# Two-layer trunk: token mixer, cross-attention, dense FFN, then routed mixture of experts

A Trainium2 kernel in Tile, and a series of changes to it. Each change is traced through the code, then its result is given.

`Stream` fetches weight tiles into `rp` on the sync queue, `ahead` tiles deep, and splits each block not marked `full` into `hi` and `lo` parts with ACT and DVE, so that `mm3` can form a product from three matmuls. Two layers run a mixer and cross-attention; layer 0 ends in a dense SwiGLU and layer 1 in eight routed experts of seven 512-wide steps each. `moe_pass` gathers tokens into `xg` with one-hot matmuls, runs the experts, and scatters `y` back into `h`; a second pass under `tc.If` handles experts with more than 128 tokens. Small pieces of work wait in the list `later`, and `swiglu` pops one at each of four points in a step. Tile supplies the semaphores and gives each tile a slot at its first write, with 18 slots in `rp`, five in `mp` and eight banks in `pp`.

## The inputs

The reference program's inputs, by name, type and shape:

~~~text
x: float32 [1, 256, 1024]
mem: float32 [1, 256, 1024]
norm_mix_g: float32 [2, 1024]
w_in: float32 [2, 1024, 2368]
conv_a_w: float32 [2, 31, 384]
conv_a_b: float32 [2, 384]
ln_a_g: float32 [2, 384]
ln_a_b: float32 [2, 384]
conv_b_w: float32 [2, 3, 320]
ln_c_g: float32 [2, 320]
ln_c_b: float32 [2, 320]
gmlp_ws: float32 [2, 5, 128, 128]
gmlp_b: float32 [2, 5, 128]
mix_out_g: float32 [2, 1024]
w_mix_out: float32 [2, 1024, 1024]
norm_x_g: float32 [2, 1024]
norm_mem_g: float32 [2, 1024]
w_xq: float32 [2, 1024, 1024]
w_xkv: float32 [2, 1024, 2048]
w_xo: float32 [2, 1024, 1024]
norm_ffn_g: float32 [2, 1024]
ffn_w_gate: float32 [1, 1024, 2816]
ffn_w_up: float32 [1, 1024, 2816]
ffn_w_down: float32 [1, 2816, 1024]
moe_router: float32 [1, 1024, 8]
moe_w_gate: float32 [1, 8, 1024, 3584]
moe_w_up: float32 [1, 8, 1024, 3584]
moe_w_down: float32 [1, 8, 3584, 1024]
norm_final_g: float32 [1024]
~~~

## The kernel

This version passes the check below. Parts that the changes do not touch are left out, as marked.

~~~python
import contextlib
import numpy as np
import concourse.bass as bass
from concourse import mybir
F32 = mybir.dt.float32
F32R = mybir.dt.float32r
BF16 = mybir.dt.bfloat16
I32 = mybir.dt.int32
AF = mybir.ActivationFunctionType
OP = mybir.AluOpType
AX = mybir.AxisListType
P = 128
D = 1024
S = 256
NT = S // P
KC = D // P
AW, BW, CW = 384, 320, 320
AK, BK = 31, 3
HEADS = 4
FF = 2816
NE = 8
FE = 3584
EPS = 1e-6
RSQRT_SEED = 1597463007.0
C_MIX, C_X, C_MEM, C_FFN, C_OUT = 0, 8, 16, 24, 32
C_AW, C_AB, C_BW, C_GB = 40, 133, 136, 145
NCC = 150
KORD = [6, 7, 4, 5, 3, 0, 1, 2]
ORDER = ["6 b s k a k 6 k m g 9 k r k k t x 8 k 8 k v1000 v",
         "6 b s k a k 6 k m g 9 k r k k t 8 k v1000 v"]
TAPS = [(3, 3, 2), (3, 3, 2)]
SPL = [(j * 512, min(512, FF - j * 512)) for j in range((FF + 511) // 512)]
R_BUFS = 18
M_BUFS = 5
SPLIT_BUFS = 5
SPLIT_AHEAD = 3
SMALL_BUFS = 24
def trunk(tc, x, mem, wa, wb, wc, wl0, wk1, wl1, wff, wmoe, cc, tk, moec, ident_d, gfin, out):
    nc = tc.nc
    PE, ACT, DVE = nc.tensor, nc.scalar, nc.vector
    with contextlib.ExitStack() as c:
        c.enter_context(tc.manual_schedule())
        cp = c.enter_context(tc.tile_pool(name="cp", bufs=1))
        rp = c.enter_context(tc.tile_pool(name="rp", bufs=R_BUFS))
        mp = c.enter_context(tc.tile_pool(name="mp", bufs=M_BUFS))
        hp = c.enter_context(tc.tile_pool(name="hp", bufs=SPLIT_BUFS))
        sp = c.enter_context(tc.tile_pool(name="sp", bufs=SMALL_BUFS))
        pp = c.enter_context(tc.tile_pool(name="pp", bufs=8, space=bass.MemoryType.PSUM))
        n_ = [0]
        def nm(s):
            n_[0] += 1
            return f"{s}{n_[0]}"
        def R(shape, dt=F32, s="r"):
            return rp.tile(shape, dt, name=nm(s), tag="r")
        def M(shape, dt=F32, s="m"):
            return mp.tile(shape, dt, name=nm(s), tag="m")
        def T(shape, dt=F32):
            return sp.tile(shape, dt, name=nm("t"), tag="t")
        def mm(s="mm"):
            return pp.tile([P, 512], F32, name=nm(s), tag="mm")
        h = [cp.tile([P, D], F32, name=f"h{t}") for t in range(NT)]
        ident = cp.tile([P, P], F32, name="ident")
        cct = cp.tile([P, 2 * NCC], F32, name="cct")
        warm = sp.tile([P, 1], F32, name="warm", tag="t")
        nc.gpsimd.memset(warm, 0.0)
        def table(f):
            ACT.activation(warm, warm, f)
        table(AF.Sigmoid)
        nc.sync.dma_start(out=h[0], in_=x[0:P, :])
        nc.sync.dma_start(out=ident, in_=ident_d)
        nc.sync.dma_start(out=cct, in_=cc)
        nc.sync.dma_start(out=h[1], in_=x[P:S, :])
        def col(l, i, n=1):
            return cct[:, l * NCC + i:l * NCC + i + n]
        bg = []
        def pop(n):
            while n and bg:
                q = bg.pop(0)
                q.pop(0)()
                if q:
                    bg.append(q)
                n -= 1
        class Stream:
            def __init__(self, srcs, ahead):
                self.src = srcs
                self.parts = [(i, j, w, f) for i, (_, n, w, f) in enumerate(srcs) for j in range(n)]
                self.ahead = ahead
                self.raw, self.split, self.nd, self.ns, self.i = {}, {}, 0, 0, 0
            def dma(self, upto):
                while self.nd < min(upto, len(self.src)):
                    a, n, w, _ = self.src[self.nd]
                    r = R([P, n * w], s="w")
                    if self.nd:
                        nc.sync.dma_start(out=r, in_=a)
                    else:
                        for j in range(n):
                            nc.sync.dma_start(out=r[:, j * w:(j + 1) * w], in_=a[:, j * w:(j + 1) * w])
                    self.raw[self.nd] = r
                    self.nd += 1
            def do_split(self):
                c, j, w, full = self.parts[self.ns]
                self.dma(c + 1)
                r = self.raw[c][:, j * w:(j + 1) * w]
                if full:
                    self.split[self.ns] = r
                    self.ns += 1
                    self.dma(c + self.ahead)
                    return
                hi = hp.tile([P, w], F32R, name=nm("hi"), tag="hi")
                lo = hp.tile([P, w], F32R, name=nm("lo"), tag="lo")
                ACT.activation(hi, r, AF.Copy)
                DVE.tensor_tensor(lo, r, hi.bitcast(F32), op=OP.subtract)
                self.split[self.ns] = (hi, lo)
                self.ns += 1
                self.dma(c + self.ahead)
            def get(self, held=0):
                i = self.i
                while self.ns < min(i + 1 + SPLIT_AHEAD, i - held + SPLIT_BUFS, len(self.parts)):
                    self.do_split()
                self.i += 1
                return self.split.pop(i)
            def many(self, n):
                return [self.get(held=j) for j in range(n)]
        def mm3(ps, ah, al, bh, bl, start, stop):
            PE.matmul(ps, ah, bh, start=start, stop=False)
            PE.matmul(ps, ah, bl, start=False, stop=False)
            PE.matmul(ps, al, bh, start=False, stop=stop)
        def tok(t):
            return slice(t * P, (t + 1) * P)
        def rsqrt(v, n):
            y, vh = T([P, n]), T([P, n])
            DVE.tensor_scalar(y.bitcast(I32), v.bitcast(I32), -0.5, RSQRT_SEED, op0=OP.mult, op1=OP.add)
            DVE.tensor_scalar(vh, v, -0.5, None, op0=OP.mult)
            a = T([P, n])
# ... lines 135 to 146 left out
        class Rms:
            def __init__(self, src):
                self.src = src
                self.ss = T([P, NT, 2])
            def sq(self, t, n):
                src = self.src[t][:, n * 512:(n + 1) * 512]
                ACT.activation(M([P, 512], BF16, s="jk"), src, AF.Square, accum_out=self.ss[:, t, n:n + 1])
            def r(self):
                v = T([P, NT])
                DVE.tensor_tensor(v, self.ss[:, :, 0], self.ss[:, :, 1], op=OP.add)
                DVE.tensor_scalar(v, v, 1.0 / D, EPS, op0=OP.mult, op1=OP.add)
                return rsqrt(v, NT)
            def all(self):
                for t in range(NT):
                    for n in range(2):
                        self.sq(t, n)
                return self.r()
        def evict_hl(hi, lo, ps):
            ACT.activation(hi, ps, AF.Copy)
            DVE.tensor_tensor(lo, ps, hi.bitcast(F32), op=OP.subtract)
        def evict_bank(items):
            for hi, lo, ps, g in items:
                ACT.activation(hi, ps, AF.Copy, scale=g)
            for hi, lo, ps, g in items:
                DVE.scalar_tensor_tensor(lo, ps, g, hi.bitcast(F32), op0=OP.mult, op1=OP.subtract)
        class XT:
            def __init__(self, s="xt"):
                self.t = [R([P, 2, 4, S], F32R, s=s) for _ in range(2)]
            def hi(self, k, sl=slice(None)):
                return self.t[k // 4][:, 0, k % 4, sl]
            def lo(self, k, sl=slice(None)):
                return self.t[k // 4][:, 1, k % 4, sl]
        def transpose_in(xt, xs, l, gcol, ks):
            for k0 in range(0, len(ks), 2):
                kk = ks[k0:k0 + 2]
                ps = mm().rearrange("p (k s) -> p k s", k=2)
                for j, k in enumerate(kk):
                    for t in range(NT):
                        PE.transpose(ps[:, j, tok(t)], xs[:, t, k * P:(k + 1) * P], ident)
                evict_bank([(xt.hi(k), xt.lo(k), ps[:, j, :], col(l, gcol + k)) for j, k in enumerate(kk)])
        class Norm:
            def __init__(self, l, gcol, split=True):
                self.l, self.g, self.split = l, gcol, split
                self.xt = XT() if split else None
                self.xf = None if split else R([P, KC, S], s="xf")
                self.rms = Rms(h)
            def T(self, t, k0s=(0, 4)):
                for k0 in k0s:
                    ps = mm()
                    for j in range(4):
                        k = k0 + j
                        PE.transpose(ps[:, j * P:(j + 1) * P], h[t][:, k * P:(k + 1) * P], ident)
                    src = [(k0 + j, ps[:, j * P:(j + 1) * P], col(self.l, self.g + k0 + j)) for j in range(4)]
                    if self.split:
                        evict_bank([(self.xt.hi(k, tok(t)), self.xt.lo(k, tok(t)), p_, g) for k, p_, g in src])
                    else:
                        for k, p_, g in src:
                            if k0:
                                ev = lambda k=k, p_=p_, g=g: DVE.tensor_scalar(
                                    self.xf[:, k, tok(t)], p_, g, None, op0=OP.mult)
                                if t:
                                    bg.append([ev])
                                else:
                                    ev()
                            else:
                                ACT.activation(self.xf[:, k, tok(t)], p_, AF.Copy, scale=g)
            def stats(self):
                self.rms.sq(1, 1)
                self.r = self.rms.r()
        def proj_cm(st, xt, ps):
            wh, wl = st.get()
            for k in range(KC):
                w = slice(k * P, (k + 1) * P)
                mm3(ps, wh[:, w], wl[:, w], xt.hi(k), xt.lo(k), k == 0, k == KC - 1)
        def residual(accs, t, n):
            w = slice(n * 512, (n + 1) * 512)
            DVE.tensor_tensor(h[t][:, w], accs[t][n], h[t][:, w], op=OP.add)
        def out_parts(parts, ks, accs, src, first, last, nxt):
            for t in range(NT):
                for n in range(2):
# ... lines 227 to 237 left out
        def banks():
            return [[mm("acc") for _ in range(2)] for _ in range(NT)]
        def project_out(st, order, src, nxt, hook):
            accs = banks()
            for i, k in enumerate(order[:-3]):
                hook(i)
                out_parts([st.get()], [k], accs, src, i == 0, False, None)
            hook(KC - 3)
            out_parts(st.many(3), order[-3:], accs, src, False, True, nxt)
        class KV:
            def __init__(self, l):
                self.l = l
                self.k = [None, None]
                self.v = [None, None]
                self.nk = 0
                self.nv = 0
            def load(self):
                self.m = R([P, NT, D], s="mem")
                nc.sync.dma_start(out=self.m, in_=mem.rearrange("(t p) d -> p t d", p=P))
            def rows(self):
                return [self.m[:, t, :] for t in range(NT)]
            def stats(self):
                self.r = Rms(self.rows()).all()
            def scale(self):
                for t, m in enumerate(self.rows()):
                    ACT.activation(m, m, AF.Copy, scale=self.r[:, t:t + 1])
# ... lines 264 to 289 left out
            def split_m(self, halves=(0, 1)):
                if halves[0] == 0:
                    self.ms = XT("ms")
                for i in halves:
                    t = self.ms.t[i]
                    src = self.mt[:, 4 * i:4 * i + 4, :]
                    ACT.activation(t[:, 0], src, AF.Copy)
                    DVE.tensor_tensor(t[:, 1], src, t[:, 0].bitcast(F32), op=OP.subtract)
            def v_head(self, st, mid=None):
                hd = self.nv
                self.nv += 1
# ... lines 301 to 314 left out
            def kh(self, hd, d, i):
                return self.k[hd // 2][:, i, hd % 2, d, :]
            def vh(self, hd, m, d, i):
                return self.v[hd // 2][:, i, hd % 2, m, d * P:(d + 1) * P]
# ... lines 319 to 333 left out
        def mixer(l, st, kv, norm, start):
# ... lines 335 to 339 left out
            def load_tk():
                nc.sync.dma_start(out=tkt, in_=tk[l])
                nc.gpsimd.memset(wst[64:128, :, 0:64], 0.0)
# ... lines 343 to 351 left out
            def rr(t):
                return norm.r[:, t:t + 1]
            def tap(dst, src, k, n, wc, bc=None):
                w = col(l, wc + k)[0:n]
                if k:
                    return lambda: DVE.scalar_tensor_tensor(dst, src[:, k:k + S], w, dst, op0=OP.mult, op1=OP.add)
                if bc is None:
                    return lambda: ACT.activation(dst, src[:, 0:S], AF.Copy, scale=w)
                return lambda: ACT.activation(dst, src[:, 0:S], AF.Identity, scale=w, bias=col(l, bc)[0:n])
# ... lines 361 to 369 left out
                def channels():
                    ps = mm()
                    for t in range(NT):
                        PE.transpose(ps[:, tok(t)], g[:, t, :], ident)
                    ACT.activation(ga[:, i, pa:], ps[:, 0:S], AF.Copy)
                    bg.append([tap(ca[:, i, :], ga[:, i, :], k, P, C_AW + i * AK, C_AB + i) for k in range(AK)])
# ... lines 376 to 397 left out
            def b_channels():
                for i, n in enumerate((P, P, 64)):
                    ps = mm()
                    for t in range(NT):
                        PE.transpose(ps[0:n, tok(t)], pr[t][:, i * P:i * P + n], ident)
                    ACT.activation(gb[0:n, i, pb:], ps[0:n, 0:S], AF.Copy)
                    bg.insert(0, [tap(cb[0:n, i, :], gb[0:n, i, :], k, n, C_BW + i * BK) for k in range(BK)])
# ... lines 405 to 411 left out
            table(AF.Silu)
            def ln(dst, src, g, b, on_dve):
                def stats():
                    mv = T([P, NT, 2])
# ... lines 416 to 430 left out
                def affine(t):
                    DVE.tensor_tensor(dst[t], dst[t], g, op=OP.mult)
                    DVE.tensor_tensor(dst[t], dst[t], b, op=OP.add)
                return stats, affine
            def group_rms(c0, n, on_act):
# ... lines 436 to 438 left out
                def squares(g0=0, g1=ng):
                    for t in range(NT):
# ... lines 441 to 447 left out
                        else:
                            ACT.activation(q, y[:, t, c0:c0 + n], AF.Square)
                def scale():
                    if not on_act:
                        for t in range(NT):
# ... lines 453 to 464 left out
            def b_back():
                for t in range(NT):
                    ps = mm()
                    for i, n in enumerate((P, P, 64)):
                        PE.transpose(ps[:, i * P:i * P + n], cb[0:n, i, tok(t)], ident[0:n, 0:n])
                    b = y[:, t, AW:AW + BW]
                    DVE.tensor_tensor(b, ps[:, 0:BW], b, op=OP.mult)
                sq_bc(0, 5)
# ... lines 473 to 484 left out
            def c_gate():
                for t in range(NT):
                    u = y[:, t, AW + BW:]
                    DVE.tensor_tensor(u, cm[t], u, op=OP.mult)
                sq_bc(5, 10)
            yt = XT()
            st_c, af_c = ln(cv, cv, lncg, lncb, 0)
            def affine_c():
                for t in range(NT):
                    af_c(t)
# ... lines 495 to 521 left out
            def hook(i):
                if i == 1:
                    sc_a()
                if i == 4:
                    transpose_in(yt, y, l, C_OUT, KORD[5:8])
            project_out(st, KORD, lambda k, t: (yt.hi(k, tok(t)), yt.lo(k, tok(t))), nxt, hook)
            return nxt
        def attention(l, st, kv, norm, nxt):
            kv.v_head(st, lambda: norm.T(1))
            table(AF.Exp)
# ... lines 532 to 536 left out
            def qproj(hd):
                ps = mm().rearrange("p (d s) -> p d s", d=2)
                for d in range(2):
                    proj_cm(st, xt, ps[:, d, :])
                q[hd] = [M([P, 2, S], F32R, s="q") for _ in range(2)]
                evict_hl(q[hd][0], q[hd][1], ps)
# ... lines 543 to 563 left out
            def p_transpose(hd):
                ps = mm().rearrange("p (m s) -> p m s", m=2)
                e = p.pop(hd)
                for m in range(NT):
                    for t in range(NT):
                        PE.transpose(ps[:, m, tok(t)], e[:, t, m * P:(m + 1) * P], ident)
                pt[hd] = [M([P, NT, S], F32R, s="pt") for _ in range(2)]
                evict_hl(pt[hd][0], pt[hd][1], ps)
# ... lines 572 to 582 left out
            def osrc(k, t):
                hd, d = k // 2, k % 2
                return tuple(o[hd // 2][:, i, hd % 2, d, tok(t)] for i in range(2))
# ... lines 586 to 597 left out
            def hook(i):
                if i == 2:
                    p_transpose(2)
                    p_transpose(3)
                if i == 3:
                    values(2)
                if i == 4:
                    values(3)
            project_out(st, list(range(KC)), osrc, nxt, hook)
        later = []
        def pe_later(n=1):
            for _ in range(n):
                if later:
                    later.pop(0)()
        class Step:
            ahead = before = mid = r = nxt = half = done = None
        def up(st, s, accs, mid=None):
            np_ = s.w // 128
            per = 1024 // s.w
            def part(i, wh, wl, t):
                for j in range(per):
                    k = i * per + j
                    w = slice(j * s.w, (j + 1) * s.w)
                    a, b = s.x(k, t)
                    mm3(accs[t][:, 0:s.w], a, b, wh[:, w], wl[:, w], k == 0, k == KC - 1)
# ... lines 623 to 651 left out
        def down(st, s, hook=None):
# ... lines 653 to 655 left out
            accs = s.box["acc"]
            def src(f, t):
                fs = slice(f * P, (f + 1) * P)
                return s.ah[t][:, fs], s.al[t][:, fs]
            if s.nxt:
                out_parts(st.many(nf), list(range(nf)), accs, src, False, True, s.nxt)
                return
            def part(f, t, n, wh, wl):
                w = slice(n * 512, (n + 1) * 512)
                mm3(accs[t][n], *src(f, t), wh[:, w], wl[:, w], s.first and f == 0, s.last and f == nf - 1)
            for f in range(nf):
                w = st.get()
                for t in range(s.nt):
                    for n in range(2):
                        part(f, t, n, *w)
                        if s.half and f == nf - 1:
                            s.half(n, accs[t][n])
                if f == nf // 2 - 1 and hook:
                    hook()
            if s.done:
                s.done()
        def swiglu(st, steps):
            prev = None
            for s in steps:
                if s.before:
                    s.before()
                if s.ahead:
                    st.ahead = s.ahead
                g = [mm() for _ in range(s.nt)]
                up(st, s, g, s.mid)
                s.a = []
                for t in range(s.nt):
                    a = M([P, 512], s="a")
                    ACT.activation(a[:, 0:s.w], g[t][:, 0:s.w], AF.Silu, scale=s.r(t) if s.r else 1.0)
                    s.a.append(a)
                pe_later()
                if prev:
                    act_T(prev)
                pe_later()
                u = [mm() for _ in range(s.nt)]
                up(st, s, u)
                for t in range(s.nt):
                    a, b = s.a[t][:, 0:s.w], u[t][:, 0:s.w]
                    if s.r:
                        DVE.scalar_tensor_tensor(a, b, s.r(t), a, op0=OP.mult, op1=OP.mult)
                    else:
                        DVE.tensor_tensor(a, b, a, op=OP.mult)
                pe_later()
                if prev:
                    down(st, prev, None if s is not steps[-1] else lambda: act_T(s))
                pe_later()
                prev = s
            down(st, prev)
            pe_later(1000)
        def dense_ffn(st, norm, nxt, before):
            box = {}
            steps = []
            def first_mid():
                norm.T(1)
                table(AF.Silu)
                norm.stats()
            for i, (c0, w) in enumerate(SPL):
                s = Step()
                s.w, s.nt, s.box = w, NT, box
                s.x = lambda k, t: (norm.xt.hi(k, tok(t)), norm.xt.lo(k, tok(t)))
                s.r = lambda t: norm.r[:, t:t + 1]
                s.first, s.last = i == 0, i == len(SPL) - 1
                if i == 0:
                    s.mid = first_mid
                s.before = before.get(i)
                if s.last:
                    s.nxt = nxt
                steps.append(s)
            swiglu(st, steps)
        mct = cp.tile([P, 256], F32, name="mct")
        iota = mct[:, 128:256]
        tri = cp.tile([P, 2, P], BF16, name="tri")
        def load_moe():
            f = M([P, P], s="tri")
            nc.sync.dma_start(out=mct, in_=moec[:, 0:256])
            nc.sync.dma_start(out=f, in_=moec[:, 256:384])
            nc.gpsimd.tensor_copy(tri[:, 0, :], f)
            nc.gpsimd.memset(tri[:, 1, :], 1.0)
        def route(norm):
            rt = mct[:, 0:64].rearrange("p (k e) -> p k e", e=NE)
            earlier = mct[:, 64:128].rearrange("p (e f) -> p e f", f=NE)
            ps = mm()
            lp = ps[:, 0:NT * NE].rearrange("p (t e) -> p t e", t=NT)
            def logits(t, ks):
                for k in ks:
                    PE.matmul(lp[:, t, :], norm.xf[:, k, tok(t)], rt[:, k, :], start=k == 0, stop=k == KC - 1)
            norm.rms.sq(1, 1)
            norm.T(1, (0,))
            logits(0, range(4))
            norm.T(1, (4,))
            r = norm.rms.r()
            pop(1000)
            logits(0, range(4, KC))
            logits(1, range(KC))
            lg, rank = T([P, NT, NE]), T([P, NT, NE])
            DVE.tensor_copy(lg, lp)
            a, b = M([P, NT, NE, NE], s="rk"), M([P, NT, NE, NE], s="rk")
            other = lg.unsqueeze(2).to_broadcast([P, NT, NE, NE])
            mine = lg.unsqueeze(3).to_broadcast([P, NT, NE, NE])
            DVE.tensor_tensor(a, other, mine, op=OP.is_gt)
            DVE.tensor_tensor(b, other, mine, op=OP.is_equal)
            DVE.tensor_tensor(b, b, earlier.unsqueeze(1).to_broadcast([P, NT, NE, NE]), op=OP.mult)
            DVE.tensor_tensor(a, a, b, op=OP.add)
            DVE.tensor_reduce(rank, a, axis=AX.X, op=OP.add)
            one, two, sel = T([P, NT, NE]), T([P, NT, NE]), T([P, NT, NE])
            selb = T([P, NT, NE], BF16)
            DVE.tensor_scalar(selb, rank, 1.5, None, op0=OP.is_lt)
            DVE.tensor_scalar(sel, rank, 1.5, None, op0=OP.is_lt)
            pc = mm()
            pos = pc[:, 0:NT * NE].rearrange("p (t e) -> p t e", t=NT)
            cnt = pc[:, 32:32 + NE]
            PE.matmul(pos[:, 0, :], tri[:, 0, :], selb[:, 0, :], start=True, stop=True)
            PE.matmul(pos[:, 1, :], tri[:, 1, :], selb[:, 0, :], start=True, stop=False)
            PE.matmul(pos[:, 1, :], tri[:, 0, :], selb[:, 1, :], start=False, stop=True)
            PE.matmul(cnt, tri[:, 1, :], selb[:, 0, :], start=True, stop=False)
            PE.matmul(cnt, tri[:, 1, :], selb[:, 1, :], start=False, stop=True)
            slot = cp.tile([P, NT, NE], F32, name="slot")
            DVE.scalar_tensor_tensor(slot, pos, 1.0, sel, op0=OP.add, op1=OP.mult)
            comb = cp.tile([P, NT, NE], F32, name="comb")
            nmax = cp.tile([P, 1], I32, name="nmax")
            def weights():
                mxc = T([P, 1])
                DVE.tensor_reduce(mxc, cnt, axis=AX.X, op=OP.max)
                DVE.tensor_copy(nmax, mxc)
                DVE.tensor_scalar(one, rank, 0.5, None, op0=OP.is_lt)
                for t in range(NT):
                    DVE.tensor_scalar(lg[:, t, :], lg[:, t, :], r[:, t:t + 1], None, op0=OP.mult)
                DVE.tensor_tensor(two, sel, one, op=OP.subtract)
                m1, m2 = T([P, NT]), T([P, NT])
                a, b = T([P, NT, NE]), T([P, NT, NE])
                DVE.tensor_tensor(a, one, lg, op=OP.mult)
                DVE.tensor_tensor(b, two, lg, op=OP.mult)
                DVE.tensor_reduce(m1, a, axis=AX.X, op=OP.add)
                DVE.tensor_reduce(m2, b, axis=AX.X, op=OP.add)
                dm, ex, w1, w2 = T([P, NT]), T([P, NT]), T([P, NT]), T([P, NT])
                DVE.tensor_tensor(dm, m2, m1, op=OP.subtract)
                ACT.activation(ex, dm, AF.Exp)
                DVE.tensor_scalar(w1, ex, 1.0, None, op0=OP.add)
                DVE.reciprocal(w1, w1)
                DVE.tensor_tensor(w2, w1, ex, op=OP.mult)
                for t in range(NT):
                    DVE.tensor_scalar(one[:, t, :], one[:, t, :], w1[:, t:t + 1], None, op0=OP.mult)
                    DVE.scalar_tensor_tensor(comb[:, t, :], two[:, t, :], w2[:, t:t + 1], one[:, t, :],
                                             op0=OP.mult, op1=OP.add)
            return (slot, comb, nmax, r, []), weights
        class Final:
            def load(self):
                self.x, self.g = R([P, NT, D], s="fin"), R([P, D], s="gf")
                nc.sync.dma_start(out=self.g, in_=gfin)
                self.rms = Rms(h)
            def half(self, t, n):
                w = slice(n * 512, (n + 1) * 512)
                self.rms.sq(t, n)
                nc.gpsimd.tensor_tensor(self.x[:, t, w], h[t][:, w], self.g[:, w], op=OP.mult)
            def write(self):
                r = self.rms.r()
                for n in range(2):
                    w = slice(n * 512, (n + 1) * 512)
                    DVE.tensor_scalar(self.x[:, 0, w], self.x[:, 0, w], r[:, 0:1], None, op0=OP.mult)
                    ACT.activation(self.x[:, 1, w], self.x[:, 1, w], AF.Copy, scale=r[:, 1:2])
                    for t in range(NT):
                        nc.sync.dma_start(out=out[t * P:(t + 1) * P, w], in_=self.x[:, t, w])
        def moe_pass(l, st, routed, base, presplit=0, mid=None):
            slot, comb, nmax, r, saved = routed
            if base:
                here = T([P, NT, NE])
                DVE.tensor_scalar(here, slot, -float(base), None, op0=OP.add)
                slot = here
            xg, scat = {}, {}
            fin = Final()
            def save():
                xh, xl = R([P, NT, D], F32R, s="xh"), R([P, NT, D], F32R, s="xl")
                for t in range(NT):
                    ACT.activation(xh[:, t, :], h[t], AF.Copy, scale=r[:, t:t + 1])
                    DVE.scalar_tensor_tensor(xl[:, t, :], h[t], r[:, t:t + 1], xh[:, t, :].bitcast(F32),
                                             op0=OP.mult, op1=OP.subtract)
                saved.extend([xh, xl])
            def one_hots(dst, e, *scale):
                ops = dict(op0=OP.is_equal, op1=OP.mult) if scale else dict(op0=OP.is_equal)
                for t in range(NT):
                    DVE.tensor_scalar(dst(t), iota, slot[:, t, e:e + 1], scale[0][:, t:t + 1] if scale else None, **ops)
            def evict_x(e, k, ps):
                return xg[e][:, 0, k], xg[e][:, 1, k], ps, col(l, C_FFN + k)
            def gather_one(e):
                pg = M([P, 2, NT, P], s="pg")
                one_hots(lambda t: pg[:, 0, t, :], e, r)
                one_hots(lambda t: pg[:, 1, t, :], e)
                xg[e] = R([P, 2, KC, P], F32R, s="xg")
                def block(k0):
                    ps = mm()
                    for j in range(4):
                        for t in range(NT):
                            PE.matmul(ps[:, j * P:(j + 1) * P], h[t][:, (k0 + j) * P:(k0 + j + 1) * P],
                                      pg[:, 0, t, :], start=t == 0, stop=t == NT - 1)
                    evict_bank([evict_x(e, k0 + j, ps[:, j * P:(j + 1) * P]) for j in range(4)])
                def back():
                    ps = mm()
                    for t in range(NT):
                        PE.transpose(ps[:, tok(t)], pg[:, 1, t, :], ident)
                    s = M([P, S], F32R, s="sc")
                    ACT.activation(s, ps[:, 0:S], AF.Copy)
                    scat[e] = s
                return [lambda: block(0), lambda: block(4), back]
            def gather_two(e):
                pg = M([P, NT, 2, P], F32R, s="pg")
                for j in range(2):
                    one_hots(lambda t: pg[:, t, j, :], e + j)
                    xg[e + j] = R([P, 2, KC, P], F32R, s="xg")
                def block(k0):
                    ps = mm()
                    for j in range(2):
                        kk = slice((k0 + j) * P, (k0 + j + 1) * P)
                        for t in range(NT):
                            for i, x in enumerate(saved):
                                PE.matmul(ps[:, j * S:(j + 1) * S], x[:, t, kk], pg[:, t].rearrange("p a b -> p (a b)"),
                                          start=t + i == 0, stop=t + i == NT)
                    evict_bank([evict_x(e + i, k0 + j, ps[:, j * S + i * P:j * S + (i + 1) * P])
                                for j in range(2) for i in range(2)])
                def back():
                    ps = mm()
                    for j in range(2):
                        for t in range(NT):
                            PE.transpose(ps[:, j * S + t * P:j * S + (t + 1) * P], pg[:, t, j, :].bitcast(F32), ident)
                    s = M([P, 2, S], F32R, s="sc")
                    ACT.activation(s.rearrange("p a b -> p (a b)"), ps, AF.Copy)
                    for j in range(2):
                        scat[e + j] = s[:, j, :]
                return [lambda k0=k0: block(k0) for k0 in range(0, KC, 2)] + [back]
            def gather(e):
                if not saved:
                    return gather_one(e)
                return [] if e % 2 else gather_two(e)
            def finish(e):
                y = []
                def half(n, acc):
                    if not n:
                        y.append(R([P, 2, D], F32R, s="y"))
                    w = slice(n * 512, (n + 1) * 512)
                    evict_hl(y[0][:, 0, w], y[0][:, 1, w], acc)
                def part(t, n):
                    ps = mm()
                    w = slice(n * 512, (n + 1) * 512)
                    sc = scat[e][:, tok(t)]
                    PE.matmul(ps, sc, y[0][:, 0, w], start=True, stop=False)
                    PE.matmul(ps, sc, y[0][:, 1, w], start=False, stop=True)
                    DVE.scalar_tensor_tensor(h[t][:, w], ps, comb[:, t, e:e + 1], h[t][:, w],
                                             op0=OP.mult, op1=OP.add)
                    if e == NE - 1:
                        fin.half(t, n)
                def done():
                    if e < NE - 1:
                        later.append(lambda: None)
                    for n in range(2):
                        for t in range(NT):
                            later.append(lambda t=t, n=n: part(t, n))
                    if e == NE - 1:
                        later.append(fin.write)
                return half, done
            first = gather(0)
            for _ in range(presplit):
                st.do_split()
            later.append(first.pop())
            for f in first:
                f()
            steps = []
            nj = FE // 512
            for e in range(NE):
                box = {}
                for j in range(nj):
                    s = Step()
                    s.w, s.nt, s.box = 512, 1, box
                    s.x = lambda k, t, e=e: (xg[e][:, 0, k], xg[e][:, 1, k])
                    s.first, s.last = j == 0, j == nj - 1
                    if s.last:
                        s.half, s.done = finish(e)
                    if s.last and e == NE - 1:
                        s.before = fin.load
                    if j == nj - 1 and e + 1 < NE:
                        s.before = lambda e=e + 1: later.extend(gather(e))
                    if e == 0 and j == 0:
                        s.mid = mid
                    if (e, j) == (1, 0) and not base:
                        s.before = save
                    s.ahead = {(0,5):R_BUFS-2,(0,6):R_BUFS-4,(1,5):R_BUFS-5}.get((e, j))
                    steps.append(s)
            swiglu(st, steps)
        def seq(a, n, w, full=False):
            return [(a[i], n, w, full) for i in range(a.shape[0])]
        def group(l):
            return seq(wa[l], 2, 1024) + seq(wb[l], 2, 3 * BW) + seq(wc[l], 2, 2 * CW)
        def rest(a):
            n = a.shape[0] - 16
            return seq(a[0:n], 2, 1024, True) + seq(a[n:], 2, 1024)
        st = Stream(group(0) + rest(wl0) + seq(wff, 2, 1024) + seq(wk1[0:1], 1, 1024, True) + group(1)
                    + seq(wk1[1:2], 1, 1024, True) + rest(wl1) + seq(wmoe, 2, 1024), 3)
        st.dma(3)
        kv = KV(0)
        kv.load()
        norm = Norm(0, C_MIX)
        def start0():
            norm.T(0)
            st.do_split()
            norm.T(1)
            st.do_split()
            norm.r = norm.rms.all()
        norm = mixer(0, st, kv, norm, start0)
        nxt = Norm(0, C_FFN)
        attention(0, st, kv, norm, nxt)
        st.ahead = 6
        kv1 = KV(1)
        norm, nxt = nxt, Norm(1, C_MIX)
        dense_ffn(st, norm, nxt, {1: kv1.load, 2: kv1.stats, 3: kv1.scale, 4: kv1.prep, 5: kv1.split_m})
        st.ahead = 3
        load_moe()
        norm = nxt
        def start1():
            kv1.k_block(st)
            table(AF.Sigmoid)
            norm.T(1)
            norm.stats()
        norm = mixer(1, st, kv1, norm, start1)
        nxt = Norm(1, C_FFN, split=False)
        attention(1, st, kv1, norm, nxt)
        st.ahead = R_BUFS - 1
        routed, weights = route(nxt)
        moe_pass(1, st, routed, 0, 3, weights)
        nv = nc.values_load(routed[2][0:1, 0:1], min_val=0, max_val=S)
        with tc.If(nv > P):
            moe_pass(1, Stream(seq(wmoe, 2, 1024), 5), routed, P)
def _halves(blocks):
    a = np.stack(blocks)
    n = a.shape[0]
    return np.ascontiguousarray(a.reshape(n // 2, 2, P, 1024).transpose(0, 2, 1, 3).reshape(n // 2, P, 2048))
def _cm(w, cols):
    return w[:, cols].reshape(KC, P, P).transpose(1, 0, 2).reshape(P, 1024)
def _groups(a):
    w = a["w_in"]
    ga = np.stack([_halves([
        np.concatenate([w[l][:, o + i * P:o + (i + 1) * P] for o in (0, AW)], 1)
        .reshape(2, 4, P, 2 * P)[g].transpose(1, 0, 2).reshape(P, 1024)
        for i in range(3) for g in range(2)]) for l in range(2)])
    out = [ga]
    for c0, n in ((2 * AW, 3 * BW), (2 * AW + 3 * BW, 2 * CW)):
        v = w[:, :, c0:c0 + n]
        out.append(np.ascontiguousarray(
            v.reshape(2, KC // 2, 2, P, n).transpose(0, 1, 3, 2, 4).reshape(2, KC // 2, P, 2 * n)))
    return out
def _dense(l, a):
    def r(o, n):
        return list(range(o, o + n))
    wkv = a["w_xkv"][l]
    kb = [_cm(wkv, r(i * P, P)) for i in range(KC)]
    vb = []
    for hd in range(HEADS):
# ... lines 1015 to 1017 left out
    mo = [wm[k * P:(k + 1) * P] for k in KORD]
    q = [_cm(a["w_xq"][l], r(i * P, P)) for i in range(KC)]
    xo = [a["w_xo"][l][k * P:(k + 1) * P] for k in range(KC)]
    rest = vb[0:6] + mo + vb[6:8] + q + xo
    if l == 0:
        return _halves(kb + rest)
    return np.stack(kb[0:2]), _halves(kb[2:8] + rest)
def _ffn_blocks(wg, wu, wd, spl):
    def up(w, c0, n):
        per = 1024 // n
        b = w[:, c0:c0 + n].reshape(KC // per, per, P, n)
        return [b[i].transpose(1, 0, 2).reshape(P, 1024) for i in range(KC // per)]
    def dn(c0, n):
        return [wd[c0 + f * P:c0 + (f + 1) * P] for f in range(n // P)]
    return [(up(wg, c0, n), up(wu, c0, n), dn(c0, n)) for c0, n in spl]
def _pipeline(steps):
    blocks = []
    prev = None
    for g, u, d in steps:
        blocks += g + u
        if prev is not None:
            blocks += prev
        prev = d
    return blocks + prev
def _layout(a):
# ... lines 1043 to 1050 left out
    steps = []
    for e in range(NE):
        steps += _ffn_blocks(a["moe_w_gate"][0, e], a["moe_w_up"][0, e], a["moe_w_down"][0, e],
                             [(j * 512, 512) for j in range(FE // 512)])
# ... lines 1055 to 1057 left out
    for l in range(2):
        for o, n in ((C_MIX, "norm_mix_g"), (C_X, "norm_x_g"), (C_MEM, "norm_mem_g"), (C_FFN, "norm_ffn_g"),
                     (C_OUT, "mix_out_g")):
            cc[l, :, o:o + KC] = a[n][l].reshape(KC, P).T
        for i in range(3):
            cc[l, :, C_AW + i * AK:C_AW + (i + 1) * AK] = a["conv_a_w"][l][:, i * P:(i + 1) * P].T
            cc[l, :, C_AB + i] = a["conv_a_b"][l][i * P:(i + 1) * P]
            n = P if i < 2 else 64
            cc[l, 0:n, C_BW + i * BK:C_BW + (i + 1) * BK] = a["conv_b_w"][l][:, i * P:i * P + n].T
        cc[l, :, C_GB:C_GB + 5] = a["gmlp_b"][l].T
# ... lines 1068 to 1075 left out
    mc = np.zeros((P, 384), np.float32)
    mc[:, 0:64] = a["moe_router"][0].reshape(KC, P, NE).transpose(1, 0, 2).reshape(P, 64)
    mc[:, 64:128] = np.tril(np.ones((NE, NE), np.float32), -1).reshape(1, 64)
    mc[:, 128:256] = np.arange(1, P + 1, dtype=np.float32)[None]
    mc[:, 256:384] = np.triu(np.ones((P, P), np.float32), 1)
# ... lines 1081 to 1084 left out
_INS = ["x", "mem", "wa", "wb", "wc", "wl0", "wk1", "wl1", "wff", "wmoe", "cc", "tk", "moec", "ident", "gfin"]
_OUTS = [((S, D), "float32")]
def kernel(**inputs):
# ... lines 1088 to 1093 left out
    for name in _INS:
        a = np.ascontiguousarray(laid[name])
        arrays[f"in_{name}_dram"] = a
        args.append(nc.dram_tensor(f"in_{name}_dram", a.shape, mybir.dt.from_np(a.dtype), kind="ExternalInput").ap())
    for i, (shape, dtype) in enumerate(_OUTS):
        dt = mybir.dt.from_np(np.dtype(dtype))
        args.append(nc.dram_tensor(f"out_{i}_dram", shape, dt, kind="ExternalOutput").ap())
# ... lines 1101 to 1105 left out
~~~

## The check

Each version is built for the chip and then run in the instruction-level simulator with its race detector on. The run must end, and the outputs must be finite and agree with the reference within bounds. A version can fail by a data race (a PSUM bank conflict among them), a semaphore race, a deadlock, NaN or inf, wrong values, a read of memory that it has not written, or a refusal by the build. The simulator fills memory that was never written with NaN and refuses most reads of bytes that still belong to an earlier tile. Tile gives a tile its slot at its first write; tiles of one tag take their slots in the order in which the code first writes them, while other ready work may be reordered; a deadlock over slots is found when the kernel is built.

## Change 1, to the kernel above

~~~diff
--- before.py
+++ after.py
@@ -935,7 +935,7 @@
                         s.half, s.done = finish(e)
                     if s.last and e == NE - 1:
                         s.before = fin.load
-                    if j == nj - 1 and e + 1 < NE:
+                    if j == 3 and e + 1 < NE:
                         s.before = lambda e=e + 1: later.extend(gather(e))
                     if e == 0 and j == 0:
                         s.mid = mid
~~~

Each expert's call to `gather` for the next expert, with its one-hots and `xg` tiles, moves from the last of its seven steps to the step `j == 3`. Two things are to be checked: whether the `rp` slots left by `st.ahead` at that step cover every live `xg`, `xh` and `xl` tile, and whether `M_BUFS` slots cover `pg` and the longer-held `scat` tiles.

A step takes 12 blocks, four each for `g`, `u` and the previous `down`, two blocks to a weight tile; step (0, 0) takes eight. After `get` of block i, blocks up to i + 3 are split, and each split calls `self.dma(c + self.ahead)`. At (0, 3) `st.ahead` is still `R_BUFS - 1` = 17; its first reduction stands at (0, 5).

The `g` half of (0, 3) ends with block 35, so block 38, the first half of tile 19, is the last one split. Tiles 19 to 35 hold 17 slots, and `xg[0]`, read until (0, 6), holds the eighteenth. `block(0)` now makes the first write of `xg[1]`, an ACT evict. The next slot comes from tile 19 once block 39 is split, by an ACT copy written behind that evict. The Trainium skill, "PSUM — Partial Sum Buffer", calls ScalarE's queue strict FIFO. `tc.manual_schedule()` keeps ACT's instructions in written order, so the evict waits for the slot, and the split waits behind the evict.

`scat[1]` is written by `back`, two pops later, so the question about the longer-held `scat` tiles is never reached.

Verdict: it deadlocks.

Result: the version deadlocked.

~~~text
DeadlockException: Deadlock detected!
Tile xg1094_6505 (needed by I-6562, InstActivation from kernel.py::169) is waiting for a slot of tag 'r' of pool 'rp' (bufs=18); all of that tag's slots are held by w1004_6145, w1013_6175, w1018_6197, w1024_6221, w1029_6243, w1039_6277, w1044_6299, w1051_6324, w1056_6346, w1062_6369, w1067_6391, w1077_6425, w1082_6447, w1087_6470, w1092_6492, w1100_6521, w1105_6543, xg965_6011.
If the tiles on a line above must be live at the same time, raise bufs= for their tag or give some of them another tag.
  line 1101, in kernel: with _tile.TileContext(nc) as tc:
~~~

## Change 2, to the kernel above

~~~diff
--- before.py
+++ after.py
@@ -909,7 +909,7 @@
                         fin.half(t, n)
                 def done():
                     if e < NE - 1:
-                        later.append(lambda: None)
+                        later.extend([lambda: None] * (1 if e else 5))
                     for n in range(2):
                         for t in range(NT):
                             later.append(lambda t=t, n=n: part(t, n))
@@ -939,9 +939,9 @@
                         s.before = lambda e=e + 1: later.extend(gather(e))
                     if e == 0 and j == 0:
                         s.mid = mid
-                    if (e, j) == (1, 0) and not base:
+                    if (e, j) == (1, 2) and not base:
                         s.before = save
-                    s.ahead = {(0,5):R_BUFS-2,(0,6):R_BUFS-4,(1,5):R_BUFS-5}.get((e, j))
+                    s.ahead = {(0,5):R_BUFS-2,(0,6):R_BUFS-3,(1,1):R_BUFS-4,(1,5):R_BUFS-5}.get((e, j))
                     steps.append(s)
             swiglu(st, steps)
         def seq(a, n, w, full=False):
~~~

Expert 0's `done` now queues five empty entries before its `part` calls, `save` moves from step (1, 0) to (1, 2), and the `s.ahead` schedule changes at (0, 6) and (1, 1). Two things are to be checked: whether `save` reads `h` before any `part` of expert 0 adds into it, and whether the prefetched weights, `xg`, `y`, `xh` and `xl` fit in `R_BUFS` slots.

`done` of expert 0 runs in the `down` of step (1, 0) and queues five empty entries, then four `part` calls. One entry is popped at the end of (1, 0) and four in (1, 1). `s.before()` opens (1, 2), so `save` reads `h` ahead of every `part`.

In the first pass (1, 0) needs 15 weight tiles, `xg[1]` and `y`, 17 slots; (1, 2) needs 14 and four more, 18. The pass with `base` P obeys the same `s.ahead` table, though there `saved` already holds `xh` and `xl`. Its step (1, 0) ends on block 91, with block 94 split last: the first half of tile 47. `self.dma(47 + 15)` makes tiles 47 to 61 hold 15 slots; `xg[1]`, `xh` and `xl` take the other three, and all of them are still to be read in (1, 6). `half` then makes the first write of `y` on ACT. Tile 47 is freed only by the split of block 95, an ACT copy written in (1, 1), behind that evict. Neither can go first.

Verdict: it deadlocks.

Result: the version deadlocked.

~~~text
DeadlockException: Deadlock detected!
Tile y3399_16021 (needed by I-16022, InstActivation from kernel.py::165) is waiting for a slot of tag 'r' of pool 'rp' (bufs=18); all of that tag's slots are held by w3312_15659, w3317_15681, w3322_15704, w3327_15726, w3337_15769, w3347_15803, w3352_15825, w3357_15848, w3362_15870, w3368_15893, w3373_15915, w3383_15949, w3388_15971, w3393_15994, w3398_16016, xg3093_14786, xh1315_7422, xl1316_7423.
If the tiles on a line above must be live at the same time, raise bufs= for their tag or give some of them another tag.
  line 1101, in kernel: with _tile.TileContext(nc) as tc:
~~~

## Change 3, to the kernel above

~~~diff
--- before.py
+++ after.py
@@ -916,12 +916,11 @@
                     if e == NE - 1:
                         later.append(fin.write)
                 return half, done
-            first = gather(0)
-            for _ in range(presplit):
-                st.do_split()
-            later.append(first.pop())
-            for f in first:
+            for i, f in enumerate(gather(0)):
                 f()
+                if i == 0:
+                    for _ in range(presplit):
+                        st.do_split()
             steps = []
             nj = FE // 512
             for e in range(NE):
~~~

All closures of `gather(0)`, `back` included, now run before the step loop, and the `presplit` splits are issued after the first closure instead of before all of them. Two things are to be checked: whether `xg[0]` and the weight tiles that `do_split` fetches get `rp` slots in the new first-write order, and whether `mp` has slots for `scat[0]` from its earlier write to its last read.

When the loop over `gather(0)` starts, no split has run since attention's `st.many(3)`, which left blocks 0 and 1 split and, under `st.ahead = 3`, weight tiles up to 2 fetched. `block(0)` writes `xg[0]` beside tiles 1 and 2. The three splits cover blocks 2 to 4, whose tiles are already fetched, and prefetch at 17 reaches tile 18. Tiles 2 to 18 and `xg[0]` make 18 slots. By then `norm.xf` has released its slot: its last readers are the `logits` matmuls, written earlier and needing none of these tiles, and `pg`, which `block(0)` reads, depends on their result.

`back` reads `pg` by transposes and then writes `scat[0]`: two of five `mp` slots, with `pg` finished before step (0, 0) writes its `a`. In the kernel above `back` was the first `pe_later` of (0, 0), so from that point to the last `part` in (1, 1) the same tile is held through the same steps. The second pass has `presplit` 0, so its order of `rp` writes is unchanged.

Verdict: it passes the check.

Result: the version passed the check.

## Change 4, on top of change 3

~~~diff
--- before.py
+++ after.py
@@ -752,6 +752,9 @@
             pop(1000)
             logits(0, range(4, KC))
             logits(1, range(KC))
+            xn = R([P, NT, D], s="xn")
+            for t in range(NT):
+                ACT.activation(xn[:, t, :], h[t], AF.Copy, scale=r[:, t:t + 1])
             lg, rank = T([P, NT, NE]), T([P, NT, NE])
             DVE.tensor_copy(lg, lp)
             a, b = M([P, NT, NE, NE], s="rk"), M([P, NT, NE, NE], s="rk")
@@ -829,67 +832,37 @@
             xg, scat = {}, {}
             fin = Final()
             def save():
-                xh, xl = R([P, NT, D], F32R, s="xh"), R([P, NT, D], F32R, s="xl")
-                for t in range(NT):
-                    ACT.activation(xh[:, t, :], h[t], AF.Copy, scale=r[:, t:t + 1])
-                    DVE.scalar_tensor_tensor(xl[:, t, :], h[t], r[:, t:t + 1], xh[:, t, :].bitcast(F32),
-                                             op0=OP.mult, op1=OP.subtract)
-                saved.extend([xh, xl])
-            def one_hots(dst, e, *scale):
-                ops = dict(op0=OP.is_equal, op1=OP.mult) if scale else dict(op0=OP.is_equal)
-                for t in range(NT):
-                    DVE.tensor_scalar(dst(t), iota, slot[:, t, e:e + 1], scale[0][:, t:t + 1] if scale else None, **ops)
-            def evict_x(e, k, ps):
-                return xg[e][:, 0, k], xg[e][:, 1, k], ps, col(l, C_FFN + k)
-            def gather_one(e):
-                pg = M([P, 2, NT, P], s="pg")
-                one_hots(lambda t: pg[:, 0, t, :], e, r)
-                one_hots(lambda t: pg[:, 1, t, :], e)
-                xg[e] = R([P, 2, KC, P], F32R, s="xg")
+                saved.append(R([P, NT, D], s="hs"))
+                for t in range(NT):
+                    ACT.activation(saved[0][:, t, :], h[t], AF.Copy)
+            def gather(e):
+                box = {}
+                def one_hot():
+                    pg = M([P, 2, NT, P], s="pg")
+                    for t in range(NT):
+                        DVE.tensor_scalar(pg[:, 0, t, :], iota, slot[:, t, e:e + 1], r[:, t:t + 1],
+                                          op0=OP.is_equal, op1=OP.mult)
+                    for t in range(NT):
+                        DVE.tensor_scalar(pg[:, 1, t, :], iota, slot[:, t, e:e + 1], None, op0=OP.is_equal)
+                    box["pg"] = pg
+                    xg[e] = R([P, 2, KC, P], F32R, s="xg")
                 def block(k0):
                     ps = mm()
                     for j in range(4):
+                        kk = slice((k0 + j) * P, (k0 + j + 1) * P)
                         for t in range(NT):
-                            PE.matmul(ps[:, j * P:(j + 1) * P], h[t][:, (k0 + j) * P:(k0 + j + 1) * P],
-                                      pg[:, 0, t, :], start=t == 0, stop=t == NT - 1)
-                    evict_bank([evict_x(e, k0 + j, ps[:, j * P:(j + 1) * P]) for j in range(4)])
+                            src = saved[0][:, t, kk] if saved else h[t][:, kk]
+                            PE.matmul(ps[:, j * P:(j + 1) * P], src, box["pg"][:, 0, t, :],
+                                      start=t == 0, stop=t == NT - 1)
+                    evict_bank([(xg[e][:, 0, k0 + j], xg[e][:, 1, k0 + j], ps[:, j * P:(j + 1) * P],
+                                 col(l, C_FFN + k0 + j)) for j in range(4)])
                 def back():
                     ps = mm()
                     for t in range(NT):
-                        PE.transpose(ps[:, tok(t)], pg[:, 1, t, :], ident)
-                    s = M([P, S], F32R, s="sc")
-                    ACT.activation(s, ps[:, 0:S], AF.Copy)
-                    scat[e] = s
-                return [lambda: block(0), lambda: block(4), back]
-            def gather_two(e):
-                pg = M([P, NT, 2, P], F32R, s="pg")
-                for j in range(2):
-                    one_hots(lambda t: pg[:, t, j, :], e + j)
-                    xg[e + j] = R([P, 2, KC, P], F32R, s="xg")
-                def block(k0):
-                    ps = mm()
-                    for j in range(2):
-                        kk = slice((k0 + j) * P, (k0 + j + 1) * P)
-                        for t in range(NT):
-                            for i, x in enumerate(saved):
-                                PE.matmul(ps[:, j * S:(j + 1) * S], x[:, t, kk], pg[:, t].rearrange("p a b -> p (a b)"),
-                                          start=t + i == 0, stop=t + i == NT)
-                    evict_bank([evict_x(e + i, k0 + j, ps[:, j * S + i * P:j * S + (i + 1) * P])
-                                for j in range(2) for i in range(2)])
-                def back():
-                    ps = mm()
-                    for j in range(2):
-                        for t in range(NT):
-                            PE.transpose(ps[:, j * S + t * P:j * S + (t + 1) * P], pg[:, t, j, :].bitcast(F32), ident)
-                    s = M([P, 2, S], F32R, s="sc")
-                    ACT.activation(s.rearrange("p a b -> p (a b)"), ps, AF.Copy)
-                    for j in range(2):
-                        scat[e + j] = s[:, j, :]
-                return [lambda k0=k0: block(k0) for k0 in range(0, KC, 2)] + [back]
-            def gather(e):
-                if not saved:
-                    return gather_one(e)
-                return [] if e % 2 else gather_two(e)
+                        PE.transpose(ps[:, tok(t)], box["pg"][:, 1, t, :], ident)
+                    scat[e] = M([P, S], F32R, s="sc")
+                    ACT.activation(scat[e], ps[:, 0:S], AF.Copy)
+                return [one_hot, lambda: block(0), lambda: block(4), back]
             def finish(e):
                 y = []
                 def half(n, acc):
@@ -916,7 +889,9 @@
                     if e == NE - 1:
                         later.append(fin.write)
                 return half, done
-            for i, f in enumerate(gather(0)):
+            first = gather(0)
+            later.append(first.pop())
+            for i, f in enumerate(first):
                 f()
                 if i == 0:
                     for _ in range(presplit):
@@ -940,7 +915,7 @@
                         s.mid = mid
                     if (e, j) == (1, 0) and not base:
                         s.before = save
-                    s.ahead = {(0,5):R_BUFS-2,(0,6):R_BUFS-4,(1,5):R_BUFS-5}.get((e, j))
+                    s.ahead = {(0,5):R_BUFS-2,(0,6):R_BUFS-4}.get((e, j))
                     steps.append(s)
             swiglu(st, steps)
         def seq(a, n, w, full=False):
~~~

One single-expert `gather` with a deferred `one_hot` replaces the paired form, `save` keeps one F32 copy of `h`, and `route` writes a normalised copy `xn`. Two things are to be checked: whether all four closures of `gather(e + 1)` are popped before that expert's first step reads `xg`, and whether `rp` holds `xn`, `hs`, `xg`, `y` and the prefetched weights under the new `s.ahead`.

`swiglu` calls `pe_later()` four times in a step. `later` is empty when (e, 6) begins: expert 0's `back` leaves in (0, 0), and the empty entry and four `part` calls of the previous expert are gone by the end of (e, 1). The four closures of `gather(e + 1)` are therefore popped one by one inside (e, 6), and `up` of (e + 1, 0) finds `xg` complete. Expert 1's blocks read `h` directly while `saved` is empty; the first `part` comes in (1, 1), after `save` at (1, 0).

`xn` has no reader, so its slot returns after its two ACT writes. The pass starts with 17 weight tiles and `xg[0]`, 18 slots. At (0, 6) there are 14, `xg[0]` and `xg[1]`; at (1, 0) 14, `xg[1]`, `hs` and `y`; at later (e, 6) 14, two `xg` and `hs`, 17 in all. At (7, 6) the stream has fewer than 14 tiles left, and with `xg[7]`, `hs` and the two `Final` tiles the count stays below 18. In the second pass (0, 5) needs 16, `xg[0]` and `hs`, again 18.

Verdict: it passes the check.

Result: the version passed the check.

## Change 5, on top of change 4

~~~diff
--- before.py
+++ after.py
@@ -37,7 +37,7 @@
 SMALL_BUFS = 24
 def trunk(tc, x, mem, wa, wb, wc, wl0, wk1, wl1, wff, wmoe, cc, tk, moec, ident_d, gfin, out):
     nc = tc.nc
-    PE, ACT, DVE = nc.tensor, nc.scalar, nc.vector
+    PE, ACT, DVE, POOL = nc.tensor, nc.scalar, nc.vector, nc.gpsimd
     with contextlib.ExitStack() as c:
         c.enter_context(tc.manual_schedule())
         cp = c.enter_context(tc.tile_pool(name="cp", bufs=1))
@@ -752,9 +752,6 @@
             pop(1000)
             logits(0, range(4, KC))
             logits(1, range(KC))
-            xn = R([P, NT, D], s="xn")
-            for t in range(NT):
-                ACT.activation(xn[:, t, :], h[t], AF.Copy, scale=r[:, t:t + 1])
             lg, rank = T([P, NT, NE]), T([P, NT, NE])
             DVE.tensor_copy(lg, lp)
             a, b = M([P, NT, NE, NE], s="rk"), M([P, NT, NE, NE], s="rk")
@@ -781,23 +778,22 @@
             DVE.scalar_tensor_tensor(slot, pos, 1.0, sel, op0=OP.add, op1=OP.mult)
             comb = cp.tile([P, NT, NE], F32, name="comb")
             nmax = cp.tile([P, 1], I32, name="nmax")
+            a, dm, ex, w1, w2 = T([P, NT, NE]), T([P, NT, 1]), T([P, NT]), T([P, NT]), T([P, NT])
             def weights():
+                POOL.tensor_scalar(one, rank, 0.5, None, op0=OP.is_lt)
+                POOL.tensor_tensor(two, sel, one, op=OP.subtract)
+                POOL.tensor_tensor(a, two, one, op=OP.subtract)
+                POOL.tensor_tensor(a, a, lg, op=OP.mult)
+                for w in (4, 2):
+                    POOL.tensor_tensor(a[:, :, 0:w], a[:, :, 0:w], a[:, :, w:2 * w], op=OP.add)
+                POOL.tensor_tensor(dm, a[:, :, 0:1], a[:, :, 1:2], op=OP.add)
+                for t in range(NT):
+                    ACT.activation(ex[:, t:t + 1], dm[:, t, :], AF.Exp, scale=r[:, t:t + 1])
+                table(AF.Silu)
+            def combine():
                 mxc = T([P, 1])
                 DVE.tensor_reduce(mxc, cnt, axis=AX.X, op=OP.max)
                 DVE.tensor_copy(nmax, mxc)
-                DVE.tensor_scalar(one, rank, 0.5, None, op0=OP.is_lt)
-                for t in range(NT):
-                    DVE.tensor_scalar(lg[:, t, :], lg[:, t, :], r[:, t:t + 1], None, op0=OP.mult)
-                DVE.tensor_tensor(two, sel, one, op=OP.subtract)
-                m1, m2 = T([P, NT]), T([P, NT])
-                a, b = T([P, NT, NE]), T([P, NT, NE])
-                DVE.tensor_tensor(a, one, lg, op=OP.mult)
-                DVE.tensor_tensor(b, two, lg, op=OP.mult)
-                DVE.tensor_reduce(m1, a, axis=AX.X, op=OP.add)
-                DVE.tensor_reduce(m2, b, axis=AX.X, op=OP.add)
-                dm, ex, w1, w2 = T([P, NT]), T([P, NT]), T([P, NT]), T([P, NT])
-                DVE.tensor_tensor(dm, m2, m1, op=OP.subtract)
-                ACT.activation(ex, dm, AF.Exp)
                 DVE.tensor_scalar(w1, ex, 1.0, None, op0=OP.add)
                 DVE.reciprocal(w1, w1)
                 DVE.tensor_tensor(w2, w1, ex, op=OP.mult)
@@ -805,7 +801,7 @@
                     DVE.tensor_scalar(one[:, t, :], one[:, t, :], w1[:, t:t + 1], None, op0=OP.mult)
                     DVE.scalar_tensor_tensor(comb[:, t, :], two[:, t, :], w2[:, t:t + 1], one[:, t, :],
                                              op0=OP.mult, op1=OP.add)
-            return (slot, comb, nmax, r, []), weights
+            return (slot, comb, nmax, r, []), weights, combine
         class Final:
             def load(self):
                 self.x, self.g = R([P, NT, D], s="fin"), R([P, D], s="gf")
@@ -823,7 +819,7 @@
                     ACT.activation(self.x[:, 1, w], self.x[:, 1, w], AF.Copy, scale=r[:, 1:2])
                     for t in range(NT):
                         nc.sync.dma_start(out=out[t * P:(t + 1) * P, w], in_=self.x[:, t, w])
-        def moe_pass(l, st, routed, base, presplit=0, mid=None):
+        def moe_pass(l, st, routed, base, presplit=0, early=None, most=None):
             slot, comb, nmax, r, saved = routed
             if base:
                 here = T([P, NT, NE])
@@ -889,13 +885,21 @@
                     if e == NE - 1:
                         later.append(fin.write)
                 return half, done
+            def prepare(e):
+                first, *rest = gather(e)
+                first()
+                later.extend(rest)
             first = gather(0)
             later.append(first.pop())
+            if most:
+                later.append(most)
             for i, f in enumerate(first):
                 f()
                 if i == 0:
                     for _ in range(presplit):
                         st.do_split()
+                    if early:
+                        early()
             steps = []
             nj = FE // 512
             for e in range(NE):
@@ -910,9 +914,7 @@
                     if s.last and e == NE - 1:
                         s.before = fin.load
                     if j == nj - 1 and e + 1 < NE:
-                        s.before = lambda e=e + 1: later.extend(gather(e))
-                    if e == 0 and j == 0:
-                        s.mid = mid
+                        s.before = lambda e=e + 1: prepare(e)
                     if (e, j) == (1, 0) and not base:
                         s.before = save
                     s.ahead = {(0,5):R_BUFS-2,(0,6):R_BUFS-4}.get((e, j))
@@ -956,8 +958,8 @@
         nxt = Norm(1, C_FFN, split=False)
         attention(1, st, kv1, norm, nxt)
         st.ahead = R_BUFS - 1
-        routed, weights = route(nxt)
-        moe_pass(1, st, routed, 0, 3, weights)
+        routed, weights, combine = route(nxt)
+        moe_pass(1, st, routed, 0, 3, weights, combine)
         nv = nc.values_load(routed[2][0:1, 0:1], min_val=0, max_val=S)
         with tc.If(nv > P):
             moe_pass(1, Stream(seq(wmoe, 2, 1024), 5), routed, P)
~~~

The routing weights are split into `weights`, run early on `POOL` and `ACT`, and `combine`, queued in `later`; `xn` is removed and `prepare` issues `one_hot` at once. Two things are to be checked: whether the `POOL` sums and the Exp scaled by `r` give the former `ex`, and whether `combine` runs before `comb` is read, with the bank of `cnt` safely held until then.

`one` marks the top expert and `two` the second, so `a` becomes `(two - one) * lg`. The loop folds eight columns to four and to two, and `dm` adds the last pair: the second logit minus the first, not yet normalised. Exp with `scale=r[:, t:t + 1]` gives exp(r * (second - first)), which equals the former difference of logits already multiplied by `r`. `rank`, `sel` and `lg` are SBUF tiles, so GpSimd, which cannot access PSUM, touches none; `cnt` is still read by DVE.

`later` opens with `back` of expert 0, then `combine`. They leave at the first two `pe_later` calls of step (0, 0). `comb` is first read by a `part` in (1, 1), and `nmax` by `values_load` after the pass. Until `combine`, the bank `pc` shares `pp` with the two `block` banks, `g` and `back`'s bank, five of eight, and `u` is taken after it. Tile keeps `pc` until the reduce over `cnt` has read it, so no later matmul lands there.

Verdict: it passes the check.

Result: the version passed the check.

## Change 6, on top of change 4

~~~diff
--- before.py
+++ after.py
@@ -37,7 +37,7 @@
 SMALL_BUFS = 24
 def trunk(tc, x, mem, wa, wb, wc, wl0, wk1, wl1, wff, wmoe, cc, tk, moec, ident_d, gfin, out):
     nc = tc.nc
-    PE, ACT, DVE = nc.tensor, nc.scalar, nc.vector
+    PE, ACT, DVE, POOL = nc.tensor, nc.scalar, nc.vector, nc.gpsimd
     with contextlib.ExitStack() as c:
         c.enter_context(tc.manual_schedule())
         cp = c.enter_context(tc.tile_pool(name="cp", bufs=1))
@@ -805,7 +805,7 @@
                     DVE.tensor_scalar(one[:, t, :], one[:, t, :], w1[:, t:t + 1], None, op0=OP.mult)
                     DVE.scalar_tensor_tensor(comb[:, t, :], two[:, t, :], w2[:, t:t + 1], one[:, t, :],
                                              op0=OP.mult, op1=OP.add)
-            return (slot, comb, nmax, r, []), weights
+            return (slot, comb, nmax, xn), weights
         class Final:
             def load(self):
                 self.x, self.g = R([P, NT, D], s="fin"), R([P, D], s="gf")
@@ -824,26 +824,20 @@
                     for t in range(NT):
                         nc.sync.dma_start(out=out[t * P:(t + 1) * P, w], in_=self.x[:, t, w])
         def moe_pass(l, st, routed, base, presplit=0, mid=None):
-            slot, comb, nmax, r, saved = routed
+            slot, comb, nmax, xn = routed
             if base:
                 here = T([P, NT, NE])
                 DVE.tensor_scalar(here, slot, -float(base), None, op0=OP.add)
                 slot = here
             xg, scat = {}, {}
             fin = Final()
-            def save():
-                saved.append(R([P, NT, D], s="hs"))
-                for t in range(NT):
-                    ACT.activation(saved[0][:, t, :], h[t], AF.Copy)
             def gather(e):
                 box = {}
                 def one_hot():
-                    pg = M([P, 2, NT, P], s="pg")
+                    pg = M([P, NT, P], s="pg")
                     for t in range(NT):
-                        DVE.tensor_scalar(pg[:, 0, t, :], iota, slot[:, t, e:e + 1], r[:, t:t + 1],
-                                          op0=OP.is_equal, op1=OP.mult)
-                    for t in range(NT):
-                        DVE.tensor_scalar(pg[:, 1, t, :], iota, slot[:, t, e:e + 1], None, op0=OP.is_equal)
+                        DVE.tensor_scalar(pg[:, t, :], iota, slot[:, t, e:e + 1], None,
+                                          op0=OP.is_equal)
                     box["pg"] = pg
                     xg[e] = R([P, 2, KC, P], F32R, s="xg")
                 def block(k0):
@@ -851,15 +845,14 @@
                     for j in range(4):
                         kk = slice((k0 + j) * P, (k0 + j + 1) * P)
                         for t in range(NT):
-                            src = saved[0][:, t, kk] if saved else h[t][:, kk]
-                            PE.matmul(ps[:, j * P:(j + 1) * P], src, box["pg"][:, 0, t, :],
+                            PE.matmul(ps[:, j * P:(j + 1) * P], xn[:, t, kk], box["pg"][:, t, :],
                                       start=t == 0, stop=t == NT - 1)
                     evict_bank([(xg[e][:, 0, k0 + j], xg[e][:, 1, k0 + j], ps[:, j * P:(j + 1) * P],
                                  col(l, C_FFN + k0 + j)) for j in range(4)])
                 def back():
                     ps = mm()
                     for t in range(NT):
-                        PE.transpose(ps[:, tok(t)], box["pg"][:, 1, t, :], ident)
+                        PE.transpose(ps[:, tok(t)], box["pg"][:, t, :], ident)
                     scat[e] = M([P, S], F32R, s="sc")
                     ACT.activation(scat[e], ps[:, 0:S], AF.Copy)
                 return [one_hot, lambda: block(0), lambda: block(4), back]
@@ -889,9 +882,7 @@
                     if e == NE - 1:
                         later.append(fin.write)
                 return half, done
-            first = gather(0)
-            later.append(first.pop())
-            for i, f in enumerate(first):
+            for i, f in enumerate(gather(0)):
                 f()
                 if i == 0:
                     for _ in range(presplit):
@@ -909,13 +900,12 @@
                         s.half, s.done = finish(e)
                     if s.last and e == NE - 1:
                         s.before = fin.load
-                    if j == nj - 1 and e + 1 < NE:
+                    if j == 3 and e + 1 < NE:
                         s.before = lambda e=e + 1: later.extend(gather(e))
                     if e == 0 and j == 0:
                         s.mid = mid
-                    if (e, j) == (1, 0) and not base:
-                        s.before = save
-                    s.ahead = {(0,5):R_BUFS-2,(0,6):R_BUFS-4}.get((e, j))
+                    if e == 0:
+                        s.ahead = {2: R_BUFS - 3, 5: R_BUFS - 4}.get(j)
                     steps.append(s)
             swiglu(st, steps)
         def seq(a, n, w, full=False):
@@ -955,7 +945,7 @@
         norm = mixer(1, st, kv1, norm, start1)
         nxt = Norm(1, C_FFN, split=False)
         attention(1, st, kv1, norm, nxt)
-        st.ahead = R_BUFS - 1
+        st.ahead = R_BUFS - 2
         routed, weights = route(nxt)
         moe_pass(1, st, routed, 0, 3, weights)
         nv = nc.values_load(routed[2][0:1, 0:1], min_val=0, max_val=S)
~~~

Every gather now reads the normalised copy `xn` with an unscaled one-hot, `save` is dropped, `gather` moves to step `j == 3`, and the prefetch depths are lowered. Two things are to be checked: whether `rp` always has a slot for `xn`, `xg`, `y` and the prefetched weights under the new `ahead` values, and whether `M_BUFS` slots cover `pg`, the longer-held `scat` tiles and the activation tiles.

`xn` now keeps a slot for both passes. At the start `st.ahead` is 16, giving 16 weight tiles, `xn` and `xg[0]`: 18, once the `logits` matmuls, written earlier, have released `norm.xf`. Step (0, 2) sets 15. In (0, 3) `xg[1]` is first written after block 38, the first half of tile 19, so tiles 19 to 33 are 15, and with `xn`, `xg[0]` and `xg[1]` make 18. From (0, 5) on the depth is 14; (1, 0) adds `xn`, `xg[1]` and `y`, and (e, 3) adds `xn` and two `xg`, 17 each. At (7, 6) fewer weight tiles are left in the stream, so the two `Final` tiles also fit. The second pass reaches the same 18 at (0, 3).

In `mp`, `pg` is popped first in (e, 3) beside `scat[e]`; `scat[e - 1]` was last read in (e, 1). `back` reads `pg` last and then writes `scat[e + 1]`, so from (e, 4) to (e + 1, 1) two `scat` tiles stay. Never more than two tiles stand beside a step's own. The version it starts from already runs (e + 1, 0) and its `act_T` with two `scat` tiles held.

Verdict: it passes the check.

Result: the version passed the check.

## Change 7, to the kernel above

~~~diff
--- before.py
+++ after.py
@@ -909,7 +909,7 @@
                         fin.half(t, n)
                 def done():
                     if e < NE - 1:
-                        later.append(lambda: None)
+                        later.extend([lambda: None] * (1 if e else 5))
                     for n in range(2):
                         for t in range(NT):
                             later.append(lambda t=t, n=n: part(t, n))
@@ -939,9 +939,9 @@
                         s.before = lambda e=e + 1: later.extend(gather(e))
                     if e == 0 and j == 0:
                         s.mid = mid
-                    if (e, j) == (1, 0) and not base:
+                    if (e, j) == (1, 2) and not base:
                         s.before = save
-                    s.ahead = {(0,5):R_BUFS-2,(0,6):R_BUFS-4,(1,5):R_BUFS-5}.get((e, j))
+                    s.ahead = {(0,5):R_BUFS-2,(1,1):R_BUFS-4,(1,5):R_BUFS-5}.get((e, j))
                     steps.append(s)
             swiglu(st, steps)
         def seq(a, n, w, full=False):
~~~

Expert 0's `done` now queues five empty entries, `save` moves to step (1, 2), and `s.ahead` drops its entry at (0, 6) and gains one at (1, 1). Two things are to be checked: whether `rp` has slots for `xg[1]`, `y`, `xh` and `xl` at their first writes under that schedule, and whether `save` reads `h` before any `part` of expert 0 updates it.

The `s.ahead` table is used by both passes, while only `save` is guarded by `not base`. In the first pass (1, 0) needs 16 weight tiles, `xg[1]` and `y`, and (1, 2) needs 14, `xg[1]`, `y`, `xh` and `xl`, 18 each. In the pass with `base` P, `xh` and `xl` are live from the start, and the depth, set to 16 at (0, 5), stays there until (1, 1).

There the `down` of (1, 0) ends on block 91, with block 94, the first half of tile 47, split last. Its `self.dma(47 + 16)` asks for tile 62, while tiles 47 to 61 hold 15 slots and `xg[1]`, `xh`, `xl` hold three. That fetch waits for tile 47, freed by the split of block 95 in (1, 1). `y`, next of the tag, may only be written after tile 62, so its ACT evict in `half` waits too. `tc.manual_schedule()` keeps ACT's instructions in written order and the split is written behind this evict: the circle is closed.

`save` itself is sound: five empty pops fill (1, 0) and (1, 1), and `s.before()` precedes the `part` calls of (1, 2).

Verdict: it deadlocks.

Result: the version deadlocked.

~~~text
DeadlockException: Deadlock detected!
Tile w3399_16018 (needed by I-16019, InstDMACopy from kernel.py::94) is waiting for a slot of tag 'r' of pool 'rp' (bufs=18); all of that tag's slots are held by w3312_15659, w3317_15681, w3322_15704, w3327_15726, w3333_15749, w3338_15771, w3348_15805, w3353_15827, w3358_15850, w3363_15872, w3369_15895, w3374_15917, w3384_15951, w3389_15973, w3394_15996, xg3093_14786, xh1315_7422, xl1316_7423.
If the tiles on a line above must be live at the same time, raise bufs= for their tag or give some of them another tag.
  line 1101, in kernel: with _tile.TileContext(nc) as tc:
~~~
